# A change to a kernel

A Trainium2 kernel in raw Bass. Each change is traced through the code before it is run; then its result is given, and at the end why.

## The inputs

From the reference program:

~~~python
D_MODEL = 2048
BATCH = 1
SEQ = 256
DEPTH = 1
MIX_WIDTH = D_MODEL
RWKV_WIDTH = MIX_WIDTH // 2
CONV_WIDTH = MIX_WIDTH - RWKV_WIDTH
HEAD_DIM = 64
RWKV_HEADS = RWKV_WIDTH // HEAD_DIM
CONV_GROUPS = CONV_WIDTH // HEAD_DIM
CONV_K = 3
DECAY_LORA = max(32, int(round(1.8 * RWKV_WIDTH ** 0.5 / 32)) * 32)
AAA_LORA = max(32, int(round(1.8 * RWKV_WIDTH ** 0.5 / 32)) * 32)
GATE_LORA = max(32, int(round(0.6 * RWKV_WIDTH ** 0.8 / 32)) * 32)
RWKV_COLS = 3 * RWKV_WIDTH + DECAY_LORA + AAA_LORA + GATE_LORA
CONV_COLS = 3 * CONV_WIDTH
IN_COLS = RWKV_COLS + CONV_COLS
NORM_EPS = 1e-6
GN_EPS = 64e-5
PEER_HEADS = 8
N_KEYS = 128
N_EXPERTS = N_KEYS * N_KEYS
PEER_QUERY_DIM = 256
PEER_HALF = PEER_QUERY_DIM // 2
PEER_TOPK = 16
PEER_TOKEN_BLOCK = 128
kernel_name = 'hybrid_rwkv7_shortconv_peer_layer'
_drawn_inputs = setup_inputs
def setup_inputs(seed: int = 0) -> dict:
    key = jax.random.key(seed)
    ks = jax.random.split(key, 32)
    L, D = DEPTH, D_MODEL
    nrm = lambda k, shape, std: jax.random.normal(k, shape, jnp.float32) * std
    return {
        'x': nrm(ks[0], (BATCH, SEQ, D), 1.0),
        'c': nrm(ks[1], (BATCH, D), 1.0),
        'ada_w': nrm(ks[2], (L, D, 6 * D), 0.5 * D ** -0.5),
        'ada_b': nrm(ks[3], (L, 6 * D), 0.01),
        'pre_mix_w': 1.0 + nrm(ks[4], (L, D), 0.02),
        'post_mix_w': 1.0 + nrm(ks[5], (L, D), 0.02),
        'w_in': nrm(ks[6], (L, D, IN_COLS), D ** -0.5),
        'rwkv_mix': jax.random.uniform(ks[7], (L, RWKV_COLS), jnp.float32),
        'w0': -1.0 + nrm(ks[8], (L, RWKV_WIDTH), 0.5),
        'w_up': nrm(ks[9], (L, DECAY_LORA, RWKV_WIDTH), 0.1),
        'a0': nrm(ks[10], (L, RWKV_WIDTH), 0.1),
        'a_up': nrm(ks[11], (L, AAA_LORA, RWKV_WIDTH), 0.5 * AAA_LORA ** -0.5),
        'g_up': nrm(ks[12], (L, GATE_LORA, RWKV_WIDTH), GATE_LORA ** -0.5),
        'k_k': 0.85 + nrm(ks[13], (L, RWKV_WIDTH), 0.05),
        'k_a': 1.0 + nrm(ks[14], (L, RWKV_WIDTH), 0.05),
        'r_k': nrm(ks[15], (L, RWKV_HEADS, HEAD_DIM), 0.1),
        'ln_x_w': 1.0 + nrm(ks[16], (L, RWKV_WIDTH), 0.02),
        'ln_x_b': nrm(ks[17], (L, RWKV_WIDTH), 0.01),
        'conv_w': nrm(ks[18], (L, CONV_K, CONV_WIDTH), CONV_K ** -0.5),
        'conv_norm_w': 1.0 + nrm(ks[19], (L, CONV_WIDTH), 0.02),
        'w_out': nrm(ks[20], (L, MIX_WIDTH, D), MIX_WIDTH ** -0.5),
        'pre_ffn_w': 1.0 + nrm(ks[21], (L, D), 0.02),
        'post_ffn_w': 1.0 + nrm(ks[22], (L, D), 0.02),
        'w_q': nrm(ks[23], (L, D, PEER_HEADS * PEER_QUERY_DIM), D ** -0.5),
        'sub_keys_1': nrm(ks[24], (L, PEER_HEADS, N_KEYS, PEER_HALF), PEER_HALF ** -0.5),
        'sub_keys_2': nrm(ks[25], (L, PEER_HEADS, N_KEYS, PEER_HALF), PEER_HALF ** -0.5),
        'expert_u': nrm(ks[26], (L, N_EXPERTS, D), D ** -0.5),
        'expert_v': nrm(ks[27], (L, N_EXPERTS, D), (PEER_HEADS * PEER_TOPK) ** -0.5),
    }
def setup_inputs(seed=0):
    import zlib
    import numpy as np
    out = dict(_drawn_inputs(seed))
    spreads = {}
    factors = {'k_k': 2.943, 'ln_x_w': 3.373, 'ln_x_b': 5.758, 'post_ffn_w': 8.0}
    for name, (base, spread) in spreads.items():
        noise = np.random.default_rng([zlib.crc32(name.encode()), seed]).standard_normal(out[name].shape)
        drawn = base * np.exp(spread * noise) if base else spread * noise
        out[name] = __import__('jax').numpy.asarray(drawn.astype(out[name].dtype))
    for name, factor in factors.items():
        out[name] = (out[name] * factor).astype(out[name].dtype)
    return out
~~~

## The kernel

This version passes the check below. Parts that the changes do not touch are left out, as marked.

~~~python
from contextlib import ExitStack
import math
import numpy as np
import concourse.bass as bass
from concourse import mybir
ALU = mybir.AluOpType
ACT = mybir.ActivationFunctionType
AX = mybir.AxisListType
F32 = mybir.dt.float32
I32 = mybir.dt.int32
U32 = mybir.dt.uint32
BF16 = mybir.dt.bfloat16
P = 128
D = 2048
T = 256
TB = T // P
KC = D // P
VECS = 6
# ... lines 19 to 25 left out
R, K, V, B, C, X_ = range(6)
WSLOTS = 6
LORA = 3
PAIRS = 8
PC = 16
MIX_R, MIX_K, MIX_V, W0, A0, K_K, K_A, R_K, LN_W, LN_B, CW0, CW1, CW2, CN = range(14)
CH = 64
HALVES = (slice(0, CH), slice(CH, P))
NCH = T // CH
LEVELS = 6
# ... lines 36 to 52 left out
class Steps:
    def __init__(self, sem, names, lead=False):
        self.sem, self.names, self.per = sem, names.split(), len(names.split())
        assert len(set(self.names)) == self.per
        self.lead = self.per if lead else 0
        self.next = 0
    def at(self, name, i=0):
        return i * self.per + (self.lead + self.names.index(name) + 1)
    def done(self, ins, name):
        assert self.names[self.next % self.per] == name, (self.names[self.next % self.per], name)
        self.next += 1
        return ins.then_inc(self.sem, 1)
def build_layer(nc, x, cols, ada, w_in, w_tail, lora_up, keys,
                u_dense, u_rows, v_dense, v_rows, out):
    with ExitStack() as ctx:
        arena_size = 53200
        arena = ctx.enter_context(nc.sbuf_tensor("arena", [P, arena_size], F32))
        ps = ctx.enter_context(nc.psum_tensor("ps", [P, 4096], F32))
# ... lines 71 to 76 left out
        def view(a, *shape):
            n = int(np.prod(shape))
            v = arena[:, a:a + n]
            if len(shape) == 2:
# ... lines 81 to 86 stand in the diff
        def sem(name):
# ... lines 88 to 96 stand in the diff
        h2T = hT
        colp = new(NCOL)
        ident, ones = new(P), new(P)
# ... lines 100 to 106 stand in the diff
        modc = new(VECS, KC)
        s1c, s2c = new(KC), new(KC)
        gcol = new(2, KC)
# ... lines 110 to 130 left out
        pp, npp = [new(PC), new(PC)], new(PC)
        dz = new(3, T)
        dr, dk, dv = (dz[:, n, :] for n in range(3))
        zr, zk, zv = (new(T) for _ in range(3))
        ewa = new(2, T)
        reset = new(T)
        cs, cse, Wt, Wi, We = (new(T) for _ in range(5))
        kkr, kk2, rn, kk, kka, t1, kf, rk = (new(T) for _ in range(8))
        gT = [new(T), new(T)]
# ... lines 140 to 157 stand in the diff
        gw1 = new(D)
        junk_at = take(0)
        junk = new(D)
# ... lines 161 to 221 left out
        v0 = Steps(sem("vec_prologue"), "den rec silu " + " ".join(before_small(0)) + " xn0 xn1 " + " ".join(
            " ".join([n for n in group_sums(g) if n not in before_small(g)] +
                     (before_small(g + 1) if g + 1 < EG else []) + [f"m{g} s{g} n{g}"]) for g in range(EG)) +
            " zero dl0 dl1 dl2 ml0 ml1 ml2 res1 reset sg")
        a0 = Steps(sem("act_prologue"), "expc sq0 sq1 ln exp " + " ".join(f"e{k}" for k in range(0, KC, 2)) + " " +
# ... lines 227 to 245 stand in the diff
        p2 = Steps(sem("pe_output"), "gate1 " + " ".join(f"tr{k}" for k in range(0, KC, 2)) + " rows")
        m_sq = sem("mix_squares_summed")
# ... lines 248 to 265 left out
        turned, turn_out = sem("one_hot_turned"), sem("turned_one_hot_evacuated")
# ... lines 267 to 280 left out
        def early_free(eng, q):
# ... lines 282 to 284 left out
            eng.wait_ge(v0.sem, v0.at(f"d{g}_{pos}_1_1"))
# ... lines 286 to 290 left out
        def _(sp):
# ... lines 292 to 373 left out
        def _(pool):
            nconst = [0]
            def const(ins):
                nconst[0] += 1
# ... lines 378 to 384 stand in the diff
            const(nc.gpsimd.memset(bmean, 0.0))
            after()
# ... lines 387 to 407 left out
            for r in HALVES:
                for v, op, fill, step in ((identc, ALU.not_equal, 1.0, -1), (strict, ALU.is_gt, 0.0, 1), (incl, ALU.is_ge, 0.0, 1)):
                    after()
                    const(nc.gpsimd.affine_select(out=v[r, :], in_=v[r, :], compare_op=op, fill=fill, base=0,
                                                  pattern=[[step, CH]], channel_multiplier=-step))
# ... lines 413 to 422 stand in the diff
                    pool.wait_ge(z_out, j * 6 + (LORA + n + 1))
                    gn.done(tt(d, z[:, n, 0:T], z[:, n, 1:ZS], ALU.subtract), name)
                pool.wait_ge(vn.sem, vn.at("kkr", j))
                gn.done(tt(kk2, kkr, kkr, ALU.mult), "kk2")
# ... lines 427 to 446 stand in the diff
                    if m == 5:
                        pool.wait_ge(vm.sem, vm.at("c2", i))
                        gm.done(tt(cy, cy, z[:, B, 1:ZS], ALU.mult), "cyb")
                        pool.wait_ge(gm.sem, gm.at("cyb", i))
# ... lines 451 to 453 left out
                pool.wait_ge(vm.sem, vm.at("yc", i))
# ... lines 455 to 508 left out
        def _(act):
            act.dma_start(colp, cols).then_inc(cols_in, 16)
# ... lines 511 to 516 left out
            act.wait_ge(consts, NCONST)
# ... lines 518 to 529 left out
            def z_copy(m, dst):
                act.wait_ge(w_used, m + 1)
                nc.scalar.activation(dst, bank(6 + z_bank[0] % 2, 0, T), ACT.Copy).then_inc(z_out, 1)
                z_bank[0] += 1
            def z_copy_first(m, dst):
                act.wait_ge(w_used, m + 1)
                nc.scalar.activation(dst, bank(m, 0, T), ACT.Copy).then_inc(z_out, 1)
# ... lines 537 to 546 left out
            A = nc.scalar.activation
            flat = lambda v: v.rearrange("p a b -> p (a b)")
            def next_a(j, par):
                act.wait_ge(pn.sem, pn.at("wa", j))
                act.wait_ge(vn.sem, vn.at("npp", j))
                an.done(A(ewa[:, 0, :], bank(0, 0, T), ACT.Exp, bias=npp[:, W0:W0 + 1], scale=-1.0), "ew")
# ... lines 553 to 562 stand in the diff
                an.done(A(Wi, cs, ACT.Exp, scale=DECAY), "Wi")
                act.wait_ge(vn.sem, vn.at("cse", j))
                an.done(A(We, cse, ACT.Exp, scale=-DECAY), "We")
                act.wait_ge(pn.sem, pn.at("kks", j))
                an.done(A(rn, bank(1, 0, T), ACT.Ln, bias=cst[:, 2:3]), "lnk")
                act.wait_ge(an.sem, an.at("lnk", j))
                an.done(A(rn, rn, ACT.Exp, scale=-0.5), "rn")
            def act_round(i, par, last):
                tiles = [0]
                def copies(point):
                    while not last and tiles[0] < TILES_AT[point]:
                        t = tiles[0]
                        if t == 3:
                            act.wait_ge(gm.sem, gm.at("cyb", i))
                        z_copy(i * 6 + (LORA + 6 + t), z[:, t, 1:ZS])
# ... lines 578 to 617 stand in the diff
                copies("wa")
                act.wait_ge(pm.sem, pm.at("var", i))
                step("lny", rsy, bank(5, 0, T), ACT.Ln, bias=cst[:, 1:2])
                act.wait_ge(am.sem, am.at("lny", i))
# ... lines 622 to 666 left out
            for g in range(4):
                act.wait_ge(w_used, WOUT + 16 + 4 * (g + 1))
                for h in range(2):
                    nc.scalar.activation(qT[:, 4 * g + 2 * h:4 * g + 2 * h + 2, :], bank3(2 * (g % 2) + h, 2), ACT.Copy).then_inc(q_out, 1)
                if g == 0:
                    act.wait_ge(p2.sem, p2.at("rows"))
# ... lines 673 to 675 left out
                for b in range(TB):
                    act.wait_ge(sc_ps, 2 * g + b + 1)
                    nc.scalar.activation(scores[b][:, 4 * g:4 * g + 4, :], bank3(4 + 2 * (g % 2) + b, 4), ACT.Copy).then_inc(sc_out, 1)
            for j in range(NKEYS):
# ... lines 680 to 684 left out
                nc.scalar.activation(dense[:, :, j // 2, :, j % 2], bank(5 + j % 2, 0, T).rearrange("p (b t) -> p b t", b=TB), ACT.Copy).then_inc(tile_out, 1)
# ... lines 686 to 754 left out
        def _(pe):
            mm = nc.tensor.matmul
# ... lines 757 to 839 left out
            def next_b(j):
                pe.wait_ge(gn.sem, gn.at("kk2", j))
                pe.wait_ge(an.sem, an.at("gT", j))
# ... lines 843 to 860 left out
            def pe_round(i, par, last_round):
                S = pm
                state = [0]
                def fill(point):
                    while last_round and state[0] < OUT_AT[point]:
                        if state[0] == 0:
                            pe.wait_ge(vm.sem, (PAIRS - 1) * vm.per)
                            pe.wait_ge(z_out, LORA + 6 * PAIRS)
                        out_chunk(0, state[0])
                        state[0] += 1
                    while not last_round and state[0] < FILL_AT[point]:
                        t, e = divmod(state[0], 8)
                        slot, b = (LORA + t) % WSLOTS, 6 + (LORA + t) % 2
                        if e == 0:
                            pe.wait_ge(land[slot], i * 16 + 16 * ((LORA + 6 + t) // WSLOTS + 2))
                            pe.wait_ge(z_out, i * 6 + (LORA + 6 + t - 1))
                        last = eighth(slot, b, e)
# ... lines 878 to 991 stand in the diff
                fill("wa")
                pe.wait_ge(gm.sem, gm.at("sqy", i))
                S.done(mm(bank(5, 0, T), bmean, y, start=True, stop=True), "var")
# ... lines 995 to 1030 left out
            def rows(col, banks):
                for k in range(KC):
                    last = mm(bank(banks[k // 4], k % 4 * P, k % 4 * P + P), col[:, k:k + 1].broadcast_to([P, P]), ident, start=True, stop=True)
                return last
            pe.wait_ge(vm.sem, PAIRS * vm.per)
            pe.wait_ge(am.sem, PAIRS * am.per)
# ... lines 1037 to 1075 left out
                    pe.wait_ge(a2.sem, a2.at("rows"))
# ... lines 1077 to 1167 left out
            for j in range(NKEYS):
# ... lines 1169 to 1175 left out
                if j == D // P - 1:
                    rows(gcol[:, 1, :], (2, 3, 4, 7)).then_inc(gw2_ps, 1)
        @block.vector
        def _(dve):
            V = nc.vector
            tt, ts, stt = V.tensor_tensor, V.tensor_scalar, V.scalar_tensor_tensor
            dve.wait_ge(a0.sem, a0.at("expc"))
            v0.done(ts(tmp16, tmp16, 1.0, None, ALU.add), "den")
            dve.wait_ge(v0.sem, v0.at("den"))
# ... lines 1185 to 1194 left out
            def early_sums(g, lo, hi):
                for pos in range(lo, hi):
# ... lines 1197 to 1199 left out
                    for j in range(0 if pos else 1, 2):
                        k = 2 * pos + j
                        for v in range(2):
# ... lines 1203 to 1209 left out
                            else:
                                dve.wait_ge(v0.sem, v0.at(f"d{g}_{pos}_0_{v}" if j else f"d{g}_{pos - 1}_1_{v}"))
# ... lines 1212 to 1229 left out
            for n in range(LORA):
                dve.wait_ge(z_out, n + 1)
                if n == 0:
                    V.memset(zl[:, :, 0:1], 0.0).then_inc(zl_zero, 1)
                    dve.wait_ge(zl_zero, 1)
                v0.done(tt(dl[:, n, :], zl[:, n, 0:T], zl[:, n, 1:ZS], ALU.subtract), f"dl{n}")
            for n in range(LORA):
                dve.wait_ge(v0.sem, v0.at(f"dl{n}"))
                v0.done(stt(ml[:, n, :], dl[:, n, :], colp[:, C_ML + n:C_ML + n + 1], zl[:, n, 1:ZS], ALU.mult, ALU.add), f"ml{n}")
            v0.done(V.memset(reset, 1.0), "res1")
# ... lines 1240 to 1249 stand in the diff
                                      else colp[:, C_PP + j * PC:C_PP + (j + 1) * PC]), "pp")
                dve.wait_ge(vn.sem, vn.at("pp", j))
                vn.done(ts(npp, p_, -1.0, None, ALU.mult), "npp")
# ... lines 1253 to 1255 left out
                for n, (name, src, d, mx, o) in enumerate((("zr", "dr", dr, MIX_R, zr), ("zk", "dk", dk, MIX_K, zk), ("zv", "dv", dv, MIX_V, zv))):
                    dve.wait_ge(gn.sem, gn.at(src, j))
                    vn.done(stt(o, d, p_[:, mx:mx + 1], z[:, n, 1:ZS], ALU.mult, ALU.add), name)
                dve.wait_ge(vn.sem, vn.at("zk", j))
                vn.done(ts(kkr, zk, p_[:, K_K:K_K + 1], None, ALU.mult), "kkr")
            def next_b(j):
                dve.wait_ge(an.sem, an.at("ea", j))
                vn.done(ts(flat(ewa), flat(ewa), 1.0, None, ALU.add), "den")
                dve.wait_ge(vn.sem, vn.at("den", j))
                vn.done(V.reciprocal(flat(ewa), flat(ewa)), "sig")
                dve.wait_ge(vn.sem, vn.at("sig", j))
                vn.done(V.tensor_tensor_scan(cs, reset, ewa[:, 0, :], 0.0, ALU.mult, ALU.add), "cs")
                dve.wait_ge(vn.sem, vn.at("cs", j))
                vn.done(tt(cse, cs, ewa[:, 0, :], ALU.subtract), "cse")
            def next_c(j, par):
                p_ = pp[par]
                dve.wait_ge(an.sem, an.at("rn", j))
                vn.done(tt(kk, kkr, rn, ALU.mult), "kk")
                dve.wait_ge(vn.sem, vn.at("kk", j))
                vn.done(tt(kka, kk, ewa[:, 1, :], ALU.mult), "kka")
# ... lines 1276 to 1287 stand in the diff
                dve.wait_ge(mod_sum, i + h)
                V.tensor_reduce(modt[:, h * KC // 2:(h + 1) * KC // 2], ps[:, 1024:2048].rearrange("p (a b) -> p a b", b=P),
                                AX.X, ALU.add).then_inc(mod_red, 1)
            def vec_round(i, par, last):
# ... lines 1292 to 1295 left out
                def modulation():
                    n = tile[0]
                    k = 8 * par + n
                    dve.wait_ge(land[WSLOTS + n % 2], i * 64 + 16 * (A_BASE + n // 2 + 1))
                    if k:
# ... lines 1301 to 1320 stand in the diff
                    if m in (2, 3):
                        dve.wait_ge(S.sem, here(f"c{m - 2}"))
# ... lines 1323 to 1342 stand in the diff
                    reduce_half(0, i)
                if not last:
                    next_b(i + 1)
                dve.wait_ge(am.sem, am.at("rsy", i))
                S.done(tt(yc, yc, rsy, ALU.mult), "yn")
                dve.wait_ge(S.sem, here("yn"))
                S.done(ts(yc, yc, p_[:, LN_W:LN_W + 1], p_[:, LN_B:LN_B + 1], ALU.mult, ALU.add), "aff")
                dve.wait_ge(S.sem, here("aff"))
                S.done(tt(yc, yc, bon, ALU.add), "addb")
                dve.wait_ge(S.sem, here("addb"))
# ... lines 1353 to 1355 left out
                if par and not last:
                    reduce_half(1, i)
                    dve.wait_ge(mod_red, i + 3)
                    V.tensor_copy(mod_row(i), modt).then_inc(mod_out, 1)
# ... lines 1360 to 1413 left out
            def r(ins):
                nr[0] += 1
                return ins.then_inc(vr, 1)
# ... lines 1417 to 1495 left out
            dve.wait_ge(a2.sem, a2.at("rows"))
# ... lines 1497 to 1527 left out
            def add_row():
# ... lines 1529 to 1535 left out
                else:
                    dve.wait_ge(v_sum, n)
                    stt(total[b], row, w, total[b], ALU.mult, ALU.add).then_inc(v_sum, 1)
# ... lines 1539 to 1545 left out
            def finish(b):
# ... lines 1547 to 1549 left out
                for c in OUT_COLS:
                    stt(xf[:, b, c], ff[b][:, c], rstd[:, 12 + b:13 + b], xf[:, b, c], ALU.mult, ALU.add).then_inc(fin_v, 1)
# ... lines 1552 to 1584 left out
            while nsum[0] < TB * KTOP:
                add_row()
# ... lines 1587 to 1593 stand in the diff
OUT_AT = dict(atr=0, ktr=0, Xt0=0, T1_1=1, X1=2, Xt1=2, T1_2=3, X2=4, Xt2=4, T1_3=5, X3=6, Xt3=6, T1_4=7, X4=8, Xt4=8, T1_5=9, X5=10,
              qp=10, f=11, s2=12, s3=12, y=12, wa=13, end=14)
# ... lines 1596 to 1617 left out
def kernel(x, c, ada_w, ada_b, pre_mix_w, post_mix_w, w_in, rwkv_mix, w0, w_up, a0, a_up, g_up, k_k, k_a, r_k,
# ... lines 1619 to 1627 left out
    ab = f(ada_b)[0].reshape(VECS, D)
# ... lines 1629 to 1634 left out
    pp = np.stack([as_cols(v) for v in per], 2).reshape(P, PAIRS * PC)
    cols = np.concatenate([as_cols(f(pre_mix_w)[0]), as_cols(f(pre_ffn_w)[0]), as_cols(f(post_mix_w)[0]), as_cols(f(post_ffn_w)[0]),
# ... lines 1637 to 1672 left out
~~~

## The check

Each version is built for the chip and then run in the instruction-level simulator with its race detector on. The run must end, and the outputs must be finite and agree with the reference within bounds. A version can fail by a data race, a semaphore race, a deadlock, NaN or inf, wrong values, a read of memory that it has not written, or a refusal by the build. The simulator fills memory that was never written with NaN and refuses most reads of bytes that still belong to an earlier tile.

## Change 1, to the kernel above

~~~diff
--- before.py
+++ after.py
@@ -81,6 +81,8 @@
                 v = v.rearrange("p (a b) -> p a b", a=shape[0])
             if len(shape) == 3:
                 v = v.rearrange("p (a b c) -> p a b c", a=shape[0], b=shape[1])
+            if len(shape) == 4:
+                v = v.rearrange("p (a b c d) -> p a b c d", a=shape[0], b=shape[1], c=shape[2])
             return v
         def new(*shape):
             return view(take(int(np.prod(shape))), *shape)
@@ -88,9 +90,11 @@
             return ctx.enter_context(nc.semaphore(name))
         def bank(b, lo=0, hi=512):
             return ps[:, b * 512 + lo:b * 512 + hi]
-        def by_head(b):
-            v = ps[:, b * 512:(b + 2) * 512].rearrange("p (h c) -> p h c", h=2)[:, :, 0:P]
-            return v.rearrange("p h (a t) -> p h a t", a=2)
+        def two_banks(b, step=CH):
+            v = ps[:, b * 512:(b + 2) * 512].rearrange("p (q c) -> p q c", q=2)[:, :, 0:2 * step]
+            return v.rearrange("p q (a c) -> p q a c", a=2)
+        def bank_order(v):
+            return v.rearrange("p a q t -> p q a t")
         def bank3(b, n):
             return bank(b).rearrange("p (a b) -> p a b", a=n)
         hT = new(KC, T)
@@ -100,7 +104,7 @@
         front_at = take(0)
         lmask = new(LEVELS, CH)
         bones, bmean = new(P), new(P)
-        identc, strict, incl = new(CH), new(CH), new(CH)
+        identc, strict, incl, zeros = new(CH), new(CH), new(CH), new(CH)
         top[0] = max(top[0], front_at + 5 * TB * P)
         cst = new(4)
         silu_c, tmp16 = new(KC), new(KC)
@@ -140,18 +144,18 @@
         Gt, y, yc, bon, rsy = (new(T) for _ in range(5))
         u = new(T + 2)
         cy, csq, crs = new(T), new(T), new(T)
-        abr = new(NCH, P + CH)
-        ab, rt = abr[:, :, 0:P], abr[:, :, P:]
-        bb, kb, vb = (new(NCH, P) for _ in range(3))
-        LT = new(2, 2, CH)
+        abr = new(2, NCH, CH)
+        ab, rt = abr[:, 0, :, :], abr[:, 1, :, :]
+        bb, kb = new(NCH, CH), new(NCH, CH)
+        by_head, by_parity = new(2, 2, CH), new(2, 2, CH)
         LTm = [new(2, 2, CH) for _ in range(2)]
-        X, XT, T1 = new(2, 2, CH), new(NCH, CH), new(NCH, CH)
-        AKT = new(NCH, CH)
-        RBK = new(NCH, 2, CH)
-        vtok, btok, ktok = new(NCH, P), new(NCH, P), new(NCH, P)
-        UA = new(NCH, 2, P)
-        QPb = new(NCH, 2, P)
-        ET, Fw, St = new(2, P), new(3, P), new(2, P)
+        X, XT, T1 = new(2, 2, CH), new(2, 2, CH), new(2, 2, CH)
+        AKT = new(2, 2, CH)
+        RBK = new(2, 2, 2, CH)
+        vtok, btok, ktok = new(2, 2, CH), new(2, 2, CH), new(2, 2, CH)
+        UA = new(2, 2, 2, CH)
+        QPb = new(2, 2, 2, CH)
+        ET, Fw, St = new(2, CH), new(3, CH), new(2, CH)
         top[0] = g_at
         xs = new(TB, D)
         mixrow = new(TB, D)
@@ -227,19 +231,19 @@
                    " ".join(f"h{k}" for k in range(KC)) + " tanh za tg")
         p0 = Steps(sem("pe_prologue"), "w0 " + " ".join(f"tr{k}" for k in range(0, KC, 2)) + " " +
                    " ".join(f"c{g - 1} w{g}" for g in range(1, EG)) + f" c{EG - 1}")
-        vm = Steps(sem("vec_mixing"), "xa XT0 akt rk rbk bon " + " ".join(f"XT{m} c{m - 1}" for m in (1, 2, 3)) +
-                   " XT4 XT5 qp2 et g s2 s3 yc yn aff addb yg cout")
-        am = Steps(sem("act_mixing"), "lt vtok atok btok ktok X0 T1_1 u1 X1 T1_2 X2 T1_3 X3 T1_4 X4 T1_5 qp1 f0 f1 f2 lnc rsc y lny rsy")
-        pm = Steps(sem("pe_mixing"), "lt lts akt vtr atr btr ktr Xt0 u1 bon " + " ".join(f"T1_{m} X{m}" + (f" Xt{m}" if m < LEVELS - 1 else "") for m in range(1, LEVELS)) +
-                   " qp g_ et conv f s2 s3 y mean var")
+        vm = Steps(sem("vec_mixing"), "xa XT0 akt rk rbk bon " + " ".join(f"T1_{m} c{m - 1}" for m in (1, 2, 3)) +
+                   " T1_4 T1_5 qp2 et g s2 s3 y yc yn aff addb yg cout")
+        am = Steps(sem("act_mixing"), "lb la vtok atok btok ktok X0 u1 XT1 X1 XT2 X2 XT3 X3 XT4 X4 XT5 qp1 f0 f1 f2 lnc rsc yb lny rsy")
+        pm = Steps(sem("pe_mixing"), "lts lt akt vtr atr btr ktr Xt0 u1 bon " + " ".join(f"T1_{m} X{m}" + (f" Xt{m}" if m < LEVELS - 1 else "") for m in range(1, LEVELS)) +
+                   " qp g_ et f s2 conv yb s3 y mean var")
         gm = Steps(sem("pool_mixing"), "m1 u m2 m3 m4 m5 cyb csq sqy")
-        vn = Steps(sem("vec_next"), "pp npp zr zk zv kkr den sig cs cse kk kka t1 kf ab0 ab1 bb0 bb1 rk")
-        an = Steps(sem("act_next"), "ew ea gT vb0 vb1 Wt Wi We lnk rn")
+        vn = Steps(sem("vec_next"), "pp npp zr zk zv kkr den sig cs cse kk kka t1 kf ab bb rk")
+        an = Steps(sem("act_next"), "ew ea gT Wt Wi We lnk rn")
         pn = Steps(sem("pe_next"), "wa g kks", lead=True)
-        gn = Steps(sem("pool_next"), "dr dk dv kk2 kb0 kb1 rt")
+        gn = Steps(sem("pool_next"), "dr dk dv kk2 kb rt")
         mod_sum, mod_out = sem("modulation_turned"), sem("modulation_columns")
         mod_red = sem("modulation_half_reduced")
-        zeroed = sem("blocks_zeroed")
+        zeroed = sem("conv_start_zeroed")
         m_out = sem("mix_evacuated")
         a2 = Steps(sem("act_output"), "gw1 " + " ".join(f"lnm{b} expm{b} sx{b}0 sx{b}1 sx{b}2 sx{b}3 ln{b} exp{b}" for b in range(TB)) + " " + ACT_H + " rows")
         v2 = Steps(sem("vec_output"), "s2a s2 ga1 " + " ".join(f"sq{b} sb{b} mx{b}0 mx{b}1 mx{b}2 mx{b}3 {'m5 ga2 ' * b}sy{b} sz{b} xn{b}0 xn{b}1" for b in range(TB)) + " " + VEC_H)
@@ -378,7 +382,7 @@
                 ins.then_inc(consts, 1)
             def after():
                 pool.wait_ge(consts, nconst[0])
-            for t in (ident, lmask[:, :, :], identc, bones):
+            for t in (ident, lmask[:, :, :], identc, zeros, bones):
                 const(nc.gpsimd.memset(t, 0.0))
             for t in (ones, strict, incl):
                 const(nc.gpsimd.memset(t, 1.0))
@@ -413,10 +417,7 @@
             assert nconst[0] == NCONST, nconst[0]
             after()
             pool.wait_ge(v0.sem, v0.at(f"d{EG - 1}_{EPOS - 1}_1_1"))
-            for t in (ab, bb, kb, vb):
-                nc.gpsimd.memset(t[:, :, :], 0.0).then_inc(zeroed, 1)
             nc.gpsimd.memset(u[:, 0:2], 0.0).then_inc(zeroed, 1)
-            pool.wait_ge(zeroed, 5)
             tt = nc.gpsimd.tensor_tensor
             def next_a(j):
                 for n, (name, d) in enumerate((("dr", dr), ("dk", dk), ("dv", dv))):
@@ -427,20 +428,16 @@
             def next_b(j):
                 pool.wait_ge(an.sem, an.at("Wi", j))
                 pool.wait_ge(vn.sem, vn.at("kf", j))
-                for h in range(2):
-                    r = slice(h * 64, h * 64 + 64)
-                    pool.wait_ge(gn.sem, gn.at(("kk2", "kb0")[h], j))
-                    gn.done(tt(kb[r, :, r], kf[r, :].rearrange("p (c t) -> p c t", c=NCH),
-                               Wi[r, :].rearrange("p (c t) -> p c t", c=NCH), ALU.mult), f"kb{h}")
-                pool.wait_ge(gn.sem, gn.at("kb1", j))
+                gn.done(tt(kb, kf.rearrange("p (c t) -> p c t", c=NCH), Wi.rearrange("p (c t) -> p c t", c=NCH), ALU.mult), "kb")
                 gn.done(tt(rt, zr.rearrange("p (c t) -> p c t", c=NCH), Wt.rearrange("p (c t) -> p c t", c=NCH), ALU.mult), "rt")
             def pool_round(i, last):
-                pool.wait_ge(am.sem, am.at("lt", i))
                 flat = lambda v: v.rearrange("p a b c -> p (a b) c")
                 for m in range(1, LEVELS):
-                    if m > 2:
+                    if m <= 2:
+                        pool.wait_ge(am.sem, am.at(("lb", "la")[m - 1], i))
+                    else:
                         pool.wait_ge(pm.sem, pm.at(f"T1_{m - 2}", i))
-                    gm.done(tt(flat(LTm[m % 2]), flat(LT), lmask[:, m:m + 1, :].broadcast_to([P, NCH, CH]), ALU.mult), f"m{m}")
+                    gm.done(tt(flat(LTm[m % 2]), flat(by_parity if m % 2 else by_head), lmask[:, m:m + 1, :].broadcast_to([P, NCH, CH]), ALU.mult), f"m{m}")
                     if m == 1:
                         pool.wait_ge(z_out, i * 6 + (LORA + 6))
                         gm.done(tt(u[:, 2:], z[:, C, 1:ZS], z[:, X_, 1:ZS], ALU.mult), "u")
@@ -553,10 +550,6 @@
                 an.done(A(ewa[:, 1, :], bank(0, T), ACT.Exp, bias=npp[:, A0:A0 + 1], scale=-1.0), "ea")
                 act.wait_ge(pn.sem, pn.at("g", j))
                 an.done(A(gT[par], bank(1, 0, T), ACT.Copy), "gT")
-                act.wait_ge(vn.sem, vn.at("zv", j))
-                for h in range(2):
-                    r = slice(h * 64, h * 64 + 64)
-                    an.done(A(vb[r, :, r], zv[r, :].rearrange("p (c t) -> p c t", c=NCH), ACT.Copy), f"vb{h}")
             def next_b(j):
                 act.wait_ge(vn.sem, vn.at("cs", j))
                 an.done(A(Wt, cs, ACT.Exp, scale=-DECAY), "Wt")
@@ -578,40 +571,43 @@
                         tiles[0] += 1
                 def step(name, out, in_, func, **kw):
                     am.done(A(out, in_, func, **kw), name)
-                act.wait_ge(pm.sem, pm.at("lts", i))
-                step("lt", LT.rearrange("p a h t -> p h a t"), by_head(3), ACT.Copy)
-                act.wait_ge(pm.sem, pm.at("vtr", i))
-                step("vtok", flat(vtok), bank(0), ACT.Copy)
+                rows = lambda v: v.rearrange("p a b c -> p (a b) c")
+                whole = lambda v: v.rearrange("p a b c -> p (a b c)")
+                act.wait_ge(pm.sem, pm.at("lt", i))
+                step("lb", bank_order(by_parity), two_banks(2, P)[:, :, :, 0:CH], ACT.Copy)
+                act.wait_ge(vm.sem, vm.at("xa", i))
+                step("la", whole(by_head), bank(1, 0, T), ACT.Copy)
                 act.wait_ge(pm.sem, pm.at("atr", i))
-                step("atok", UA[:, :, 1, :], bank3(1, NCH), ACT.Copy)
-                act.wait_ge(pm.sem, pm.at("btr", i))
-                step("btok", flat(btok), bank(0), ACT.Copy)
+                step("vtok", whole(vtok), bank(0, 0, T), ACT.Copy)
+                step("atok", rows(UA[:, :, :, 1, :]), bank(0, T).rearrange("p (a t) -> p a t", t=CH), ACT.Copy)
                 act.wait_ge(pm.sem, pm.at("ktr", i))
-                step("ktok", flat(ktok), bank(1), ACT.Copy)
+                step("btok", whole(btok), bank(0, 0, T), ACT.Copy)
+                step("ktok", whole(ktok), bank(0, T), ACT.Copy)
                 act.wait_ge(pm.sem, pm.at("Xt0", i))
-                step("X0", X.rearrange("p a b c -> p (a b c)"), bank(3, 0, T), ACT.Copy)
+                step("X0", whole(X), bank(1, 0, T), ACT.Copy)
+                act.wait_ge(pm.sem, pm.at("u1", i))
+                step("u1", rows(UA[:, :, :, 0, :]), bank(5, 0, T).rearrange("p (a t) -> p a t", t=CH), ACT.Copy)
                 for m in range(1, LEVELS):
-                    act.wait_ge(pm.sem, pm.at(f"T1_{m}", i))
-                    step(f"T1_{m}", T1.rearrange("p (a c) t -> p c a t", c=2), by_head(2), ACT.Copy)
-                    if m == 1:
-                        step("u1", UA[:, :, 0, :], bank3(5, NCH), ACT.Copy)
                     copies(f"T1_{m}")
+                    act.wait_ge(pm.sem, pm.at(f"X{m}", i))
+                    step(f"XT{m}", bank_order(XT), two_banks(4), ACT.Copy)
                     if m < LEVELS - 1:
                         act.wait_ge(pm.sem, pm.at(f"Xt{m}", i))
-                        step(f"X{m}", X.rearrange("p a b c -> p (a b c)"), bank(5, 0, T), ACT.Copy)
+                        step(f"X{m}", whole(X), bank(1, 0, T), ACT.Copy)
                 act.wait_ge(pm.sem, pm.at("qp", i))
-                step("qp1", QPb[:, 0:2, :, :].rearrange("p a b c -> p (a b c)"), bank(0), ACT.Copy)
+                step("qp1", QPb[:, 0, :, :, :].rearrange("p a b c -> p (a b c)"), bank(0, 0, T), ACT.Copy)
                 copies("qp")
                 act.wait_ge(pm.sem, pm.at("f", i))
                 for c in range(3):
                     w = (c + 1) * CH - 1
-                    step(f"f{c}", Fw[:, c, :], bank(4, c * P, c * P + P), ACT.Copy, scale=Wt[:, w:w + 1])
+                    step(f"f{c}", Fw[:, c, :], bank(c % 2, c // 2 * CH, c // 2 * CH + CH), ACT.Copy, scale=Wt[:, w:w + 1])
+                act.wait_ge(pm.sem, pm.at("conv", i))
                 step("lnc", crs, bank(1, 0, T), ACT.Ln, bias=cst[:, 0:1])
                 act.wait_ge(am.sem, am.at("lnc", i))
                 step("rsc", crs, crs, ACT.Exp, scale=-0.5)
                 copies("f")
-                act.wait_ge(pm.sem, pm.at("y", i))
-                step("y", y, bank(5, 0, T), ACT.Copy)
+                act.wait_ge(pm.sem, pm.at("yb", i))
+                step("yb", bank_order(y.rearrange("p (a q t) -> p a q t", a=2, q=2)), two_banks(2), ACT.Copy)
                 copies("y")
                 if not last:
                     next_a(i + 1, 1 - par)
@@ -878,114 +874,106 @@
                         if e == 7:
                             last.then_inc(w_used, 1)
                         state[0] += 1
-                def per_head(b, w, l, r, name):
-                    for c in range(NCH):
-                        for h in HALVES:
-                            last = mm(bank(b, c * w, c * w + w)[h], l[h, c, :], r(h, c), start=True, stop=True)
+                def quarters(out, l, r, name, blocks=tuple((a, q) for a in range(2) for q in range(2))):
+                    for a in range(2):
+                        for w, q in ((0, 0), (1, 1), (0, 1), (1, 0)):
+                            if (a, w) in blocks:
+                                last = mm(out(w, a, q), l(HALVES[w], a, q), r(HALVES[w], a, q), start=True, stop=True)
                     S.done(last, name)
-                def level(l, r, name):
+                def crosswise(b, w=CH):
+                    return lambda half, a, q: bank(b + half, a * w, a * w + w)[HALVES[q]]
+                def straight(b, w=CH):
+                    return lambda half, a, q: bank(b, (2 * a + q) * w, (2 * a + q) * w + w)[HALVES[half]]
+                def turned(b, at, t, name):
                     for a in range(2):
-                        for c, h in ((0, 0), (1, 1), (0, 1), (1, 0)):
-                            last = mm(bank(2 + c, a * CH, a * CH + CH)[HALVES[h]], l[HALVES[c], a, h, :], r[HALVES[c], a, h, :], start=True, stop=True)
+                        last = nc.tensor.transpose(bank(b, at + a * P, at + a * P + P), t(a), ident)
                     S.done(last, name)
-                def turned_pairs(b, name):
-                    for a in range(2):
-                        last = nc.tensor.transpose(bank(b, a * P, a * P + P), XT[:, 2 * a:2 * a + 2, :].rearrange("p a b -> p (a b)"), ident)
-                    S.done(last, name)
-                def turned(b, t, name):
-                    for c in range(NCH):
-                        last = nc.tensor.transpose(bank(b, c * P, c * P + P), t[:, c, :], ident)
-                    S.done(last, name)
-                pe.wait_ge(vn.sem, vn.at("bb1", i))
+                blocks_of = lambda t: lambda r, a, q: t[r, a, q, :]
+                chunks_of = lambda t: lambda r, a, q: t[r, 2 * a + q, :]
+                pair_of = lambda t: lambda a: t[:, 2 * a:2 * a + 2, :].rearrange("p a b -> p (a b)")
+                both = lambda r, a, q: abr[r, :, 2 * a + q, :]
+                pe.wait_ge(vn.sem, vn.at("bb", i))
                 if not par:
                     pe.wait_ge(mod_red, i + 2)
+                quarters(straight(1), chunks_of(bb), lambda r, a, q: ab[r, 2 * a + q, :], "lts")
                 pe.wait_ge(gn.sem, gn.at("rt", i))
-                def against(b, side, name):
-                    for c in range(NCH):
-                        for n, h in enumerate(HALVES):
-                            cols = abr[h, c, :].rearrange("p (g k) -> p g k", k=CH)
-                            last = mm(bank(b, c * P, c * P + P)[h], side[h, c, h], cols[:, 0:3:2, :] if n == 0 else cols[:, 1:3, :], start=True, stop=True)
-                    S.done(last, name)
-                against(2, bb, "lt")
-                for a in range(2):
-                    for c, h in ((0, 0), (1, 1), (0, 1), (1, 0)):
-                        r = HALVES[h]
-                        last = mm(bank(3 + h, a * CH, a * CH + CH)[HALVES[c]], bb[r, 2 * a + c, r], ab[r, 2 * a + c, r], start=True, stop=True)
-                S.done(last, "lts")
-                against(5, kb, "akt")
-                pe.wait_ge(an.sem, an.at("rn", i))
-                turned(0, vb, "vtr")
-                turned(1, ab, "atr")
+                quarters(crosswise(2, P), chunks_of(bb), both, "lt")
+                quarters(crosswise(4, P), chunks_of(kb), both, "akt")
+                turned(0, 0, lambda a: zv[:, a * P:(a + 1) * P], "vtr")
+                turned(0, T, pair_of(ab), "atr")
                 fill("atr")
-                pe.wait_ge(am.sem, am.at("vtok", i))
-                turned(0, bb, "btr")
                 pe.wait_ge(am.sem, am.at("atok", i))
-                turned(1, kb, "ktr")
+                turned(0, 0, pair_of(bb), "btr")
+                turned(0, T, pair_of(kb), "ktr")
                 fill("ktr")
                 pe.wait_ge(vm.sem, vm.at("rbk", i))
-                turned_pairs(3, "Xt0")
+                turned(1, 0, lambda a: XT[:, a, :, :].rearrange("p a b -> p (a b)"), "Xt0")
                 fill("Xt0")
-                per_head(5, P, AKT, lambda h, c: vtok[h, c, :], "u1")
-                pe.wait_ge(am.sem, am.at("btok", i))
+                quarters(straight(5), blocks_of(AKT), blocks_of(vtok), "u1")
+                pe.wait_ge(am.sem, am.at("ktok", i))
                 pe.wait_ge(vn.sem, vn.at("rk", i))
                 S.done(mm(bank(0, 0, T), bones, rk, start=True, stop=True), "bon")
                 for m in range(1, LEVELS):
                     pe.wait_ge(gm.sem, gm.at(f"m{m}", i))
                     pe.wait_ge(am.sem, am.at(f"X{m - 1}", i))
-                    level(LTm[m % 2], X, f"T1_{m}")
+                    quarters(crosswise(2), blocks_of(LTm[m % 2]), blocks_of(X), f"T1_{m}")
                     fill(f"T1_{m}")
-                    pe.wait_ge(am.sem, am.at(f"T1_{m}", i))
-                    per_head(4, CH, T1, lambda h, c: XT[h, c, :], f"X{m}")
+                    if m == 1:
+                        pe.wait_ge(am.sem, am.at("u1", i))
+                    pe.wait_ge(vm.sem, vm.at(f"T1_{m}", i))
+                    quarters(crosswise(4), blocks_of(T1), blocks_of(XT), f"X{m}")
                     fill(f"X{m}")
                     if m < LEVELS - 1:
-                        pe.wait_ge(vm.sem, vm.at(f"XT{m}", i))
-                        if m == 1:
-                            pe.wait_ge(am.sem, am.at("u1", i))
-                        turned_pairs(5, f"Xt{m}")
+                        pe.wait_ge(am.sem, am.at(f"XT{m}", i))
+                        turned(1, 0, lambda a: XT[:, a, :, :].rearrange("p a b -> p (a b)"), f"Xt{m}")
                         fill(f"Xt{m}")
-                pe.wait_ge(vm.sem, vm.at("XT5", i))
-                pe.wait_ge(am.sem, am.at("ktok", i))
-                for c in range(NCH):
-                    for h in HALVES:
-                        last = mm(bank(c // 2, (c % 2) * T, (c % 2) * T + T)[h], XT[h, c, :], UA[h, c, :, :].rearrange("p a b -> p (a b)"), start=True, stop=True)
-                S.done(last, "qp")
+                pe.wait_ge(am.sem, am.at("XT5", i))
+                quarters(lambda half, a, q: bank(a, q * P, q * P + P)[HALVES[half]], blocks_of(XT),
+                         lambda r, a, q: UA[r, a, q, :, :].rearrange("p a b -> p (a b)"), "qp")
                 fill("qp")
                 pe.wait_ge(vm.sem, vm.at("qp2", i))
                 pe.wait_ge(am.sem, am.at("qp1", i))
-                for c in range(1, NCH):
-                    last = mm(bank(2, c * CH, c * CH + CH), QPb[:, c, 1, :], RBK[:, c, 0, :], start=True, stop=True)
-                S.done(last, "g_")
-                for c in (1, 2):
-                    last = mm(bank(5, (c - 1) * P, c * P), QPb[:, c, 1, :], btok[:, c, :], start=True, stop=True)
-                S.done(last, "et")
-                pe.wait_ge(gm.sem, gm.at("csq", i))
-                S.done(mm(bank(1, 0, T), bmean, csq, start=True, stop=True), "conv")
-                for c in range(3):
-                    mm(bank(4, c * P, c * P + P), btok[:, c, :], QPb[:, c, 0, :], start=True, stop=False)
-                    last = mm(bank(4, c * P, c * P + P), ktok[:, c, :], vtok[:, c, :], start=False, stop=True)
+                sent = lambda n: lambda r, a, q: QPb[r, a, q, n, :]
+                quarters(crosswise(2), sent(1), lambda r, a, q: RBK[r, a, q, 0, :], "g_")
+                quarters(lambda half, a, q: bank(4 + half, 0, CH)[HALVES[q]], sent(1), blocks_of(btok), "et", ((0, 1), (1, 0)))
+                for a in range(2):
+                    for l, r, first in ((btok, sent(0), True), (ktok, blocks_of(vtok), False)):
+                        for w, q in ((0, 0), (1, 1), (0, 1), (1, 0)):
+                            if (a, w) != (1, 1):
+                                last = mm(bank(w, a * CH, a * CH + CH)[HALVES[q]], l[HALVES[w], a, q, :], r(HALVES[w], a, q), start=first, stop=not first)
                 S.done(last, "f")
                 fill("f")
                 pe.wait_ge(am.sem, am.at("f2", i))
                 pe.wait_ge(vm.sem, vm.at("et", i))
-                S.done(mm(bank(3, 0, P), ET[:, 0, :], Fw[:, 0, :], start=True, stop=True), "s2")
+                for r in HALVES:
+                    last = mm(bank(4, 0, CH)[r], ET[r, 1, :], Fw[r, 0, :], start=True, stop=True)
+                S.done(last, "s2")
+                pe.wait_ge(gm.sem, gm.at("csq", i))
+                S.done(mm(bank(1, 0, T), bmean, csq, start=True, stop=True), "conv")
                 fill("s2")
+                pe.wait_ge(vm.sem, vm.at("g", i))
+                for a in range(2):
+                    for l, n, first in ((sent(0), 0, True), (blocks_of(vtok), 1, False)):
+                        for w, q in ((0, 0), (1, 1), (0, 1), (1, 0)):
+                            last = mm(bank(2 + w, a * CH, a * CH + CH)[HALVES[q]], l(HALVES[w], a, q), RBK[HALVES[w], a, q, n, :], start=first, stop=not first)
+                S.done(last, "yb")
                 pe.wait_ge(vm.sem, vm.at("s2", i))
-                S.done(mm(bank(3, P, 2 * P), ET[:, 1, :], St[:, 0, :], start=True, stop=True), "s3")
+                for r in HALVES:
+                    last = mm(bank(4, CH, P)[r], ET[r, 0, :], St[r, 0, :], start=True, stop=True)
+                S.done(last, "s3")
                 fill("s3")
                 pe.wait_ge(vm.sem, vm.at("s3", i))
                 for c in range(NCH):
-                    o = bank(5, c * CH, c * CH + CH)
-                    if c:
-                        mm(o, Fw[:, 0, :] if c == 1 else St[:, c - 2, :], Gt[:, c * CH:(c + 1) * CH], start=True, stop=False)
-                    mm(o, QPb[:, c, 0, :], RBK[:, c, 0, :], start=(c == 0), stop=False)
-                    last = mm(o, vtok[:, c, :], RBK[:, c, 1, :], start=False, stop=True)
+                    for r in HALVES:
+                        before = (zeros[r, :], Fw[r, 0, :], St[r, 0, :], St[r, 1, :])[c]
+                        last = mm(bank(5, c * CH, c * CH + CH)[r], before, Gt[r, c * CH:(c + 1) * CH], start=True, stop=True)
                 S.done(last, "y")
+                fill("y")
+                pe.wait_ge(vm.sem, vm.at("y", i))
+                S.done(mm(bank(4, 0, T), bmean, y, start=True, stop=True), "mean")
                 if par and not last_round:
                     pe.wait_ge(ada_used, i * 8 + 8)
                     turn_half(0)
-                fill("y")
-                pe.wait_ge(am.sem, am.at("y", i))
-                S.done(mm(bank(4, 0, T), bmean, y, start=True, stop=True), "mean")
                 if not last_round:
                     pe.wait_ge(am.sem, am.at("lnc", i))
                     next_a(i + 1)
@@ -1240,10 +1228,12 @@
             dve.wait_ge(v0.sem, v0.at("res1"))
             v0.done(V.memset(reset.rearrange("p (c t) -> p c t", c=NCH)[:, :, 0:1], 0.0), "reset")
             dve.sem_inc(mod_red, 2)
-            dve.wait_ge(zeroed, 5)
+            dve.wait_ge(zeroed, 1)
             chunked = lambda v: v.rearrange("p (c t) -> p c t", c=NCH)
             flat = lambda v: v.rearrange("p a b -> p (a b)")
+            rows = lambda v: v.rearrange("p a b c -> p (a b) c")
             every = lambda v: v.rearrange("p (a b) -> p a b", a=1).broadcast_to([P, NCH, CH])
+            each = lambda v: v.rearrange("p (a b c) -> p a b c", a=1, b=1).broadcast_to([P, 2, 2, CH])
             def next_a(j, par, first=False):
                 p_ = pp[par]
                 vn.done(V.tensor_copy(p_, colp[:, bass.ds(j * PC + C_PP, PC)] if not isinstance(j, int)
@@ -1276,12 +1266,9 @@
                 vn.done(ts(t1, ewa[:, 1, :], -1.0, p_[:, K_A:K_A + 1], ALU.add, ALU.mult), "t1")
                 dve.wait_ge(vn.sem, vn.at("t1", j))
                 vn.done(stt(kf, t1, 1.0, zk, ALU.add, ALU.mult), "kf")
-                for h in range(2):
-                    r = slice(h * 64, h * 64 + 64)
-                    vn.done(stt(ab[r, :, r], chunked(kk)[r], -1.0, chunked(We)[r], ALU.mult, ALU.mult), f"ab{h}")
-                for h in range(2):
-                    r = slice(h * 64, h * 64 + 64)
-                    vn.done(tt(bb[r, :, r], chunked(kka)[r], chunked(Wi)[r], ALU.mult), f"bb{h}")
+                vn.done(stt(ab, chunked(kk), -1.0, chunked(We), ALU.mult, ALU.mult), "ab")
+                dve.wait_ge(vn.sem, vn.at("kka", j))
+                vn.done(tt(bb, chunked(kka), chunked(Wi), ALU.mult), "bb")
                 dve.wait_ge(vn.sem, vn.at("kf", j))
                 vn.done(stt(rk, zr, p_[:, R_K:R_K + 1], kf, ALU.mult, ALU.mult), "rk")
             def reduce_half(h, i):
@@ -1301,20 +1288,21 @@
                         dve.wait_ge(ada_used, i * 8 + n)
                     ada_tile(acc, WSLOTS + n % 2, k)
                     tile[0] += 1
-                dve.wait_ge(pm.sem, pm.at("lt", i))
-                S.done(tt(XT, bank3(2, NCH)[:, :, 0:CH], every(lmask[:, 0, :]), ALU.mult), "xa")
+                dve.wait_ge(pm.sem, pm.at("lts", i))
+                S.done(tt(rows(XT), bank3(1, 2 * NCH)[:, 0:NCH, :], every(lmask[:, 0, :]), ALU.mult), "xa")
                 dve.wait_ge(S.sem, here("xa"))
-                S.done(tt(XT, XT, every(identc), ALU.add), "XT0")
+                S.done(tt(rows(XT), rows(XT), every(identc), ALU.add), "XT0")
                 dve.wait_ge(pm.sem, pm.at("akt", i))
-                S.done(tt(AKT, bank3(5, NCH)[:, :, 0:CH], every(strict), ALU.mult), "akt")
-                S.done(tt(RBK[:, :, 1, :], bank3(5, NCH)[:, :, CH:], every(incl), ALU.mult), "rk")
-                S.done(tt(RBK[:, :, 0, :], bank3(2, NCH)[:, :, CH:], every(incl), ALU.mult), "rbk")
+                S.done(tt(bank_order(AKT), two_banks(4, P)[:, :, :, 0:CH], each(strict), ALU.mult), "akt")
+                S.done(tt(bank_order(RBK[:, :, :, 1, :]), two_banks(4, P)[:, :, :, CH:], each(incl), ALU.mult), "rk")
+                dve.wait_ge(am.sem, am.at("lb", i))
+                S.done(tt(bank_order(RBK[:, :, :, 0, :]), two_banks(2, P)[:, :, :, CH:], each(incl), ALU.mult), "rbk")
                 modulation()
                 dve.wait_ge(pm.sem, pm.at("bon", i))
                 S.done(tt(bon, bank(0, 0, T), zv, ALU.mult), "bon")
                 for m in range(1, LEVELS):
-                    dve.wait_ge(pm.sem, pm.at(f"X{m}", i))
-                    S.done(tt(flat(XT), bank(4, 0, T), flat(XT), ALU.add), f"XT{m}")
+                    dve.wait_ge(pm.sem, pm.at(f"T1_{m}", i))
+                    S.done(tt(bank_order(T1), two_banks(2), each(identc), ALU.add), f"T1_{m}")
                     if m == 1:
                         dve.wait_ge(gm.sem, gm.at("u", i))
                         S.done(ts(cy, u[:, 0:T], p_[:, CW0:CW0 + 1], None, ALU.mult), "c0")
@@ -1323,20 +1311,23 @@
                         S.done(stt(cy, u[:, m - 1:m - 1 + T], p_[:, CW0 + m - 1:CW0 + m], cy, ALU.mult, ALU.add), f"c{m - 1}")
                     modulation()
                 dve.wait_ge(pm.sem, pm.at("qp", i))
-                S.done(V.tensor_copy(QPb[:, 2:4, :, :].rearrange("p a b c -> p (a b c)"), bank(1)), "qp2")
+                S.done(V.tensor_copy(QPb[:, 1, :, :, :].rearrange("p a b c -> p (a b c)"), bank(1, 0, T)), "qp2")
                 dve.wait_ge(pm.sem, pm.at("et", i))
-                S.done(tt(ET[:, :, :], bank(5, 0, 2 * P).rearrange("p (a b) -> p a b", a=2),
-                          ident.rearrange("p (a b) -> p a b", a=1).broadcast_to([P, 2, P]), ALU.add), "et")
-                S.done(tt(chunked(Gt)[:, 1:, :], chunked(bank(2, 0, T))[:, 1:, :], rt[:, 1:, :], ALU.add), "g")
+                S.done(tt(ET, ps[:, 2048:3072].rearrange("p (a b) -> p a b", a=2)[:, :, 0:CH],
+                          identc.rearrange("p (a b) -> p a b", a=1).broadcast_to([P, 2, CH]), ALU.add), "et")
+                S.done(tt(bank_order(Gt.rearrange("p (a q t) -> p a q t", a=2, q=2)), two_banks(2), bank_order(rt.rearrange("p (a q) t -> p a q t", q=2)), ALU.add), "g")
                 modulation()
                 for c, name in ((1, "s2"), (2, "s3")):
                     dve.wait_ge(pm.sem, pm.at(name, i))
                     w = (c + 1) * CH - 1
-                    S.done(stt(St[:, c - 1, :], bank(3, (c - 1) * P, c * P), Wt[:, w:w + 1], Fw[:, c, :], ALU.mult, ALU.add), name)
+                    S.done(stt(St[:, c - 1, :], bank(4, (c - 1) * CH, c * CH), Wt[:, w:w + 1], Fw[:, c, :], ALU.mult, ALU.add), name)
                 modulation()
                 assert tile[0] == 8
                 if not last:
                     next_a(i + 1, 1 - par)
+                dve.wait_ge(pm.sem, pm.at("y", i))
+                dve.wait_ge(am.sem, am.at("yb", i))
+                S.done(tt(y, bank(5, 0, T), y, ALU.add), "y")
                 dve.wait_ge(pm.sem, pm.at("mean", i))
                 S.done(tt(yc, y, bank(4, 0, T), ALU.subtract), "yc")
                 if par and not last:
@@ -1587,7 +1578,7 @@
             gate_total(1)
             finish(0)
             finish(1)
-NCONST = 53
+NCONST = 54
 WOUT = LORA + 6 * PAIRS
 FILL_AT = dict(atr=2, ktr=4, Xt0=5, T1_1=6, X1=7, Xt1=9, T1_2=10, X2=11, Xt2=13, T1_3=14, X3=15, Xt3=17, T1_4=18, X4=19, Xt4=21, T1_5=22, X5=24,
                qp=26, f=28, s2=30, s3=32, y=34, wa=38, end=48)
~~~

### Trace

1. Hunks in order.
   - `view` takes 4-D shapes. `two_banks` and `bank_order` replace PSUM `by_head`. `zeros` is added.
   - The mixing buffers become 64-wide blocks. `by_head` and `by_parity` replace `LT`, and `vb` is gone.
   - The step lists of vm, am, pm, vn, an and gn are renamed.
   - Pool: one more memset, the four block memsets dropped, one `kb`, new waits for `m1` and `m2`.
   - ACT: `vb` copies dropped, `lb` and `la` added, `XT{m}` copied here, `yb` added.
   - PE: `quarters`, products moved between banks 0 to 5, `turn_half(0)` after `mean`.
   - DVE: `zeroed` wait of 1, single `ab` and `bb`, `T1_m` gets the identity, `y` is a sum. NCONST is 54.

2. Do the step lists match issue order? `Steps.done` asserts this.
   - PE issues lts, lt, akt, vtr, atr, btr, ktr, Xt0, u1, bon, then T1_m X_m Xt_m, then qp, g_, et, f, s2, conv, yb, s3, y, mean. That is the list.
   - ACT issues lb, la, vtok, atok, btok, ktok, X0, u1, then XT1 X1 up to XT5, qp1, f0 to f2, lnc, rsc, yb. It agrees.
   - DVE issues xa, XT0, akt, rk, rbk, bon, T1_1 c0, T1_2 c1, T1_3 c2, T1_4, T1_5, qp2, et, g, s2, s3, y, yc. It agrees.
   - vn, an and gn also agree.

3. Constants and space. One memset (`zeros`) takes 53 to 54. The front block holds 384+256+256 = 896 words, under 5*TB*P = 1280, so later addresses do not move. Everything before `abr` keeps its address and the blocks after it only shrink. The hidden waits that guard the overlay by `gw1` and `junk` are not printed. The visible guard before the output phase is `pe.wait_ge(vm.sem, PAIRS * vm.per)` together with the am twin.

4. Do the removed memsets leave unwritten bytes? `ab`, `bb`, `kb` and `rt` are each written over all of [P, 4, 64] and read only there. Only `u[:, 0:2]` still needs a fill, and `dve.wait_ge(zeroed, 1)` matches its one increment. Pool writes `u[:, 2:]`, which is disjoint.

5. Operands at round start.
   - PE waits `bb`. `bb` follows `kk`, which waited `rn`, so `lnk` has left bank 1 before lts writes it.
   - `den` waited `ea`, so bank 0 is free for vtr.
   - zv's increment lies below `bb`'s count. `kb` and `rt` are covered by the gn `rt` wait.
   - Banks 4 and 5 last held mean and var. `yc` reads mean on DVE, `rsy` follows `lny`, and DVE waited `rsy` before `next_b` and so before `bb`.
   - Banks 2 and 3 after `turn_half`: an even round waits `mod_red` at i+2.

6. Layout for a=0. The loop is (w,q) = (0,0), (1,1), (0,1), (1,0).
   - lts has w=head: bank 1, column (2a+q)*64, partition half = head. `la` stores it as by_head[head, a, parity].
   - lt puts head w in bank 2+w, partition half = parity q. `lb` reads [p, head, a, t] into the bank-ordered by_parity[parity, a, head].
   - `both` is [64, 2, 64] and fills 128 columns at a*128. Columns 0:64 are ab and 64: are rt, as the rbk slice takes them.

7. Does parity alternate correctly through the levels?
   - Start: XT is by head and X (turned) by parity. m=1 masks by_parity, so its partition halves match X. Output bank 2+parity, half head, gives T1 by head, matching XT.
   - X1 goes to bank 4+head, half parity, so XT becomes by parity and Xt1 makes X by head.
   - m=2 masks by_head: matches. m=3 again by_parity, m=4 by_head, m=5 by_parity. After m=5 XT is by parity, which `UA` needs in qp.
   - Value: old XT + (A X)^T XT. New T1 = A X + I, then T1^T XT, which is the same sum. Nothing is lost by making XT a plain copy.

8. Bank hand-offs, taken one bank at a time.
   - Bank 1: xa (DVE), then la (ACT). Could these two readers collide? `act.wait_ge(vm.sem, vm.at("xa", i))` orders them. Xt0 overwrites after PE waited `atok`, later than la on am.
   - Banks 2 and 3: rbk waits `lb`, and T1_1 comes after PE's `rbk` wait. T1_m follows PE's `vm T1_{m-1}` wait from the previous trip.
   - Bank 5: u1 is written after `rbk` (akt and rk already read). X1 waits am `u1`.
   - Banks 4 and 5, middle m=3: X2 was read by XT2, waited before Xt2. Last m=5: am `X4` is beyond `XT4`.
   - Bank 0: vtr in columns 0 to 255, atr in 256 to 511. btr waits `atok`, bon waits `ktok`. qp follows XT5, which follows X5 and T1_5, past DVE's bon read.
   - f waits qp1 and qp2. conv in bank 1 follows the f2 wait.

9. SBUF overwrites. T1_m on DVE waits pm `T1_m`, issued after PE's X_{m-1} read T1. ACT's XT_m waits X_m, the last reader of old XT. `LTm` is rewritten at m=3 only after `T1_1`. `by_parity` is last read by m5, which T1_5 needed, so next round's `lb` is safe. zv is overwritten by DVE after it waited pm `s3`.

10. State products.
   - et blocks (0,1) and (1,0) are chunks 1 and 2, in banks 5 and 4, so ET[:,1] is chunk 1. s2 uses ET[r,1], s3 uses ET[r,0]: correct.
   - f puts chunk c in bank c%2, column c//2*64, as ACT reads it. The (1,1) skip is chunk 3.
   - Start flags: the Trainium skill's PSUM page says `first_mm` clears a whole bank on the written quadrants. For a=0 the four starts hit distinct bank and half pairs and their four partners finish before a=1 starts. The yb groups have the same order, so no partial sum is lost.

11. Row tiles. The same page warns of two row tiles in one bank and quadrant. `crosswise` gives each row tile its own bank. `straight`, qp, s2, s3 and y put row tile w in partition half w, so the quadrants differ, and the page measures the collision only within one bank and quadrant.

12. Final y. g now covers chunk 0 as well, so Gt is wholly written before `zeros` multiplies it. `before` is zeros, Fw0, St0, St1, as in the old recurrence. yb fills banks 2 and 3 after `vm g`. DVE `y` waits pm `y` and am `yb`. mean waits `vm y`, which is past s3's read of bank 4. `turn_half(0)` on banks 2 and 3 comes after that wait, so after ACT's yb read.

13. Can the moved `copies` deadlock? ACT copies at T1_m after X_{m-1}, and PE's fill at T1_m needs no later ACT step. Counts at T1_2=10 and T1_4=18 give tiles 1 and 2, already finished in Xt1=9 and Xt3=17 if TILES_AT follows FILL_AT (its lines are left out). Tile 4 starts at fill("y") and needs three copies, done by copies("f"). csq needs cyb, which needs c2, and c2 is before f. DVE's next_a sits before `y` as it sat before `yc`, and its inputs come from the copies up to qp. No cycle is found.

14. Operand rules. DVE's new forms have three free dims, and the skill's page on DVE operands gives tensor_tensor three 3-D patterns. Each has one PSUM input. Pool touches no PSUM. fp32 outputs throughout.

15. Weighing. No printed line yields a fault. The riskiest new access is PE's Xt0 into bank 1 while la may still read it, closed by `pe.wait_ge(am.sem, am.at("atok", i))`. What remains is hidden overlays and builder rules on 3-D patterns. The forecast is that the check will pass.

Verdict before the run: it passes the check (chance of passing: 86 in 100).

### Result

The version passed the check. It also gave the right result on a Trainium2 chip.

## Why change 1 passed

A near version failed with a data race:

~~~text
PsumBankConflict: PSUM bank conflict (core 0): Activation READ(ps) and the earlier DVE READ(ps) both use PSUM bank 1, partitions 0-31, and nothing orders them: the earlier instruction is DVE instruction #166 and engine Activation is only synchronized with DVE instructions through #164.
Prior Instruction I-12504 : DVE TensorTensor wait:S[pe_mixing]>=R[DVE_tmp_12501] out=[dt.float32@arena_set+42364:[[53200, 128], [1, 256]]] in=[dt.float32@ps_set+512:[[4096, 128], [1, 256]], dt.float32@arena_set+4660:[[53200, 128], [0, 4], [1, 64]]] op=AluOpType.mult  update:S[vec_mixing]++1
[cut]
~~~

From that version to this one:

~~~diff
--- before.py
+++ after.py
@@ -576,4 +576,5 @@
                 act.wait_ge(pm.sem, pm.at("lt", i))
                 step("lb", bank_order(by_parity), two_banks(2, P)[:, :, :, 0:CH], ACT.Copy)
+                act.wait_ge(vm.sem, vm.at("xa", i))
                 step("la", whole(by_head), bank(1, 0, T), ACT.Copy)
                 act.wait_ge(pm.sem, pm.at("atr", i))
@@ -1295,4 +1296,5 @@
                 S.done(tt(bank_order(AKT), two_banks(4, P)[:, :, :, 0:CH], each(strict), ALU.mult), "akt")
                 S.done(tt(bank_order(RBK[:, :, :, 1, :]), two_banks(4, P)[:, :, :, CH:], each(incl), ALU.mult), "rk")
+                dve.wait_ge(am.sem, am.at("lb", i))
                 S.done(tt(bank_order(RBK[:, :, :, 0, :]), two_banks(2, P)[:, :, :, CH:], each(incl), ALU.mult), "rbk")
                 modulation()
~~~

The easiest place to break was PSUM bank 1. DVE's `xa` and ACT's `la` both read its first 256 columns. `act.wait_ge(pm.sem, pm.at("lt", i))` orders `la` only behind PE, and `xa` waits only for `lts`, so neither orders the two readers. The line that does is `act.wait_ge(vm.sem, vm.at("xa", i))`.

The near version lacked it. Its message names an Activation read and DVE's I-12504, a TensorTensor multiply reading `ps_set+512` for 256 columns, which is bank 1. The other operand is one 64-wide row repeated four times, as in `xa` with `every(lmask[:, 0, :])`. The Activation instruction is not printed, but the code leaves only `la`: the next Activation read of bank 1, `X0`, waits for `Xt0`, which PE issues after its wait for `rbk` and so after `xa`.

`dve.wait_ge(am.sem, am.at("lb", i))` does the same for banks 2 and 3, where `lb` and `rbk` read different columns. The message does not reach that pair.

The deciding rule is on the PSUM skill page, and the message enforces it: two engines may not use one bank and quadrant at once, reads against reads included. Reuse up to `qp` is held by PE's waits for `atok`, `rbk`, `ktok`, `u1`, `T1_{m}` and `XT{m}`. The chip run of this version was right; the near version on a chip is not run.

The trace in hindsight. The deciding step is 8: it asks whether `xa` and `la` could collide as readers and closes it with the exact line. It closes `lb` against `rbk` too.

Step 5 is false at "DVE waited `rsy` before `next_b`". The printed order is `next_b(i + 1)` first, then `dve.wait_ge(am.sem, am.at("rsy", i))`. `bb` is issued in `next_c`, whose call is left out; it likely follows the `rsy` wait.

Step 3 is also inexact where it says that the blocks after `abr` "only shrink": `LT` (256 words) gives way to `by_head` and `by_parity` (512 words), and several blocks keep their size. The total still shrinks, because `abr`, `bb`, `kb`, `vb` and the token blocks lose more than that.

Steps 3 and 13 rested partly on left-out lines: the `gw1` and `junk` overlay guards and `TILES_AT`. The passing result settles those for the check, and also the doubt about 3-D operand patterns that step 15 leaves open.

To carry over. When a change moves PSUM reads between VectorE and ScalarE, list every pair of readers of each bank and quadrant and find the wait that orders them, since a shared wait on the TensorE producer leaves the two reads free to collide.
